# A change to a kernel

A Trainium2 kernel in raw Bass. Each change is traced through the code before it is run; then its result is given, and at the end why.

## The inputs

From the reference program:

~~~python
D_MODEL = 1024
BATCH = 1
SEQ = 1024
DEPTH = 2
N_MIXERS = 2
N_SB = (DEPTH + 1) // 2
N_MLA = DEPTH // 2
HEAD_DIM = 64
N_SB_HEADS = 12
N_MLA_HEADS = 12
MLA_Q_RANK = 768
MLA_KV_RANK = 256
MLA_NOPE = 64
MLA_ROPE = 32
MLA_QK = MLA_NOPE + MLA_ROPE
MLA_V = 64
N_MEM = 256
N_MEM_HEADS = 4
MEM_HEAD_DIM = 64
MEM_Q = N_MEM_HEADS * MEM_HEAD_DIM
MIX_WIDTH = N_SB_HEADS * HEAD_DIM + MEM_Q
SB_IN = 3 * N_SB_HEADS * HEAD_DIM + MEM_Q
MLA_IN = MLA_Q_RANK + MLA_KV_RANK + MLA_ROPE + MEM_Q
D_FF = -(-8 * D_MODEL // (3 * 256)) * 256
Q_BLOCK = 128
ROPE_THETA = 10000.0
EPS = 1e-6
kernel_name = "hybrid_stickbreak_mla_memory_swiglu"
_drawn_inputs = setup_inputs
def setup_inputs(seed: int = 0) -> dict:
    key = jax.random.key(seed)
    ks = iter(jax.random.split(key, 32))
    def w(shape, fan_in, extra=1.0):
        return jax.random.normal(next(ks), shape, jnp.float32) * (fan_in ** -0.5) * extra
    def gain(shape):
        return 1.0 + 0.05 * jax.random.normal(next(ks), shape, jnp.float32)
    res_scale = (2.0 * DEPTH) ** -0.5
    x = jax.random.normal(next(ks), (BATCH, SEQ, D_MODEL), jnp.float32)
    mem = jax.random.normal(next(ks), (BATCH, N_MEM, D_MODEL), jnp.float32)
    offset = jax.random.randint(next(ks), (BATCH, 1), 0, 1024, dtype=jnp.int32)
    positions = offset + jnp.arange(SEQ, dtype=jnp.int32)[None, :]
    return {
        "x": x,
        "mem": mem,
        "positions": positions,
        "ln_attn": gain((DEPTH, D_MODEL)),
        "w_out": w((DEPTH, MIX_WIDTH, D_MODEL), MIX_WIDTH, res_scale),
        "ln_mem": gain((DEPTH, D_MODEL)),
        "w_mem_kv": w((DEPTH, D_MODEL, 2 * MEM_Q), D_MODEL),
        "g_qn_mem": gain((DEPTH, MEM_HEAD_DIM)),
        "g_kn_mem": gain((DEPTH, MEM_HEAD_DIM)),
        "ln_ffn": gain((DEPTH, D_MODEL)),
        "w_ffn_gu": w((DEPTH, D_MODEL, 2 * D_FF), D_MODEL),
        "w_ffn_down": w((DEPTH, D_FF, D_MODEL), D_FF, res_scale),
        "sb_w_in": w((N_SB, D_MODEL, SB_IN), D_MODEL),
        "mla_w_in": w((N_MLA, D_MODEL, MLA_IN), D_MODEL),
        "mla_q_norm": gain((N_MLA, MLA_Q_RANK)),
        "mla_w_q_up": w((N_MLA, MLA_Q_RANK, N_MLA_HEADS * MLA_QK), MLA_Q_RANK),
        "mla_kv_norm": gain((N_MLA, MLA_KV_RANK)),
        "mla_w_kv_up": w((N_MLA, MLA_KV_RANK, N_MLA_HEADS * (MLA_NOPE + MLA_V)), MLA_KV_RANK),
        "mla_g_qn": gain((N_MLA, MLA_QK)),
        "mla_g_kn": gain((N_MLA, MLA_QK)),
    }
def setup_inputs(seed=0):
    import zlib
    import numpy as np
    out = dict(_drawn_inputs(seed))
    spreads = {}
    factors = {'ln_attn': 3.249,
     'ln_mem': 8.0,
     'g_qn_mem': 8.0,
     'g_kn_mem': 8.0,
     'mla_q_norm': 8.0,
     'mla_kv_norm': 8.0,
     'mla_g_qn': 8.0,
     'mla_g_kn': 8.0}
    for name, (base, spread) in spreads.items():
        noise = np.random.default_rng([zlib.crc32(name.encode()), seed]).standard_normal(out[name].shape)
        drawn = base * np.exp(spread * noise) if base else spread * noise
        out[name] = __import__('jax').numpy.asarray(drawn.astype(out[name].dtype))
    for name, factor in factors.items():
        out[name] = (out[name] * factor).astype(out[name].dtype)
    return out
~~~

## The kernel

This version passes the check below. Parts that the changes do not touch are left out, as marked.

~~~python
from contextlib import ExitStack
import concourse.bass as bass
import numpy as np
from concourse import mybir
P = 128
F32 = mybir.dt.float32
F32R = mybir.dt.float32r
I32 = mybir.dt.int32
ALU = mybir.AluOpType
ACT = mybir.ActivationFunctionType
AX = mybir.AxisListType.X
D = 1024
S = 1024
ND, NS = D // P, S // P
HALF = 512
DEPTH = 2
HD = 64
HEADS = 12
PAIRS = HEADS // 2
NOPE, ROPE = 64, 32
QK = NOPE + ROPE
Q_RANK, KV_RANK = 768, 256
MEM, MEM_HEADS = 256, 4
MEM_Q = MEM_HEADS * HD
FF = 2816
NF = FF // P
SB_Q = HEADS * HD
# ... lines 28 to 32 left out
CONST_AT = HT_AT + 2 * ND * S * 4
WORK_AT = CONST_AT + 5 * 1024
X_AT = 229344 - NS * D * 4
class Memory:
    def __init__(self, nc, at, end):
        self.nc, self.at, self.end = nc, at, end
    def __call__(self, name, shape, dtype=F32):
        size = int(np.prod(shape[1:])) * 4
        t = self.nc.alloc_sbuf_tensor_at(name, shape, dtype, offset=self.at)
        self.at += (size + 31) // 32 * 32
# ... lines 43 to 51 stand in the diff
    def __exit__(self, *exc):
        super().__exit__(*exc)
        if exc[0] is None:
            self.nc.clear_and_free_semaphores(self.semaphores)
            self.nc.all_engine_barrier()
# ... lines 57 to 62 left out
class Constants:
    def __init__(self, k, sem):
        self.k, self.t = k, [k["ident"], k["tmp_strict"], k["tmp_causal"], k["tmp_upper"], k["tmp_lower"]]
        self.filled, self.made, self.copied = sem("const_filled"), sem("const_made"), sem("const_copied")
# ... lines 67 to 74 left out
    def on_vector(self, dve):
# ... lines 76 to 79 left out
            if name == "strict":
                dve.tensor_copy(self.k[name][:, P:2 * P], self.t[n][:])
# ... lines 82 to 88 stand in the diff
    NH = ND // 2
    NU = NF
# ... lines 91 to 96 left out
    small = Memory(nc, WORK_AT + 104 * KB, WORK_AT + 104 * KB + 512)
# ... lines 98 to 153 left out
    QUARTERS = ((0, 0), (0, 1), (1, 0), (1, 1))
    LAST = NU - 1
# ... lines 156 to 162 stand in the diff
        (g_in, w_hi_done, w_lo_done, o_hi_done, o_lo_done, w_used, made, mixed, squared, root, inverse, normed, turned,
         b_raw_done, t1_made, t2_made, t3_made, t4_made, x_out) = (
# ... lines 165 to 171 left out
                             "hid_done"))
        left_out = {n: sem(f"left_out_{n}") for n in LEFT}
# ... lines 174 to 182 stand in the diff
        block = ctx.enter_context(nc.Block())
        def pairs(eng, step):
# ... lines 185 to 201 left out
        def wait_used(eng, g):
            p, i = divmod(g, NC)
            if i == NC - 1:
                eng.wait_ge(dn_made, 4 * (p + 1))
            else:
                eng.wait_ge(dn_used, (NC - 1) * p + i + 1)
        @block.sync
        def _(sp):
# ... lines 210 to 232 left out
            def load_left(g):
                p, i = divmod(g, NC)
                name = DOWN[p][0]
                if g >= RING:
                    sp.wait_ge(a_lo_done, g - RING + 1)
# ... lines 238 to 244 left out
            def load_down(g):
                p, i = divmod(g, NC)
                load_left(g)
                if p < 3:
                    if g >= RING:
                        sp.wait_ge(wd_hi_done, g - RING + 1)
# ... lines 251 to 256 left out
            def store(r, c, p, n):
                rows, cols = quarter(r, c)
# ... lines 259 to 271 stand in the diff
            sp.dma_start(w_raw[0][:, HALF:D], w_out[0:P, HALF:D]).then_inc(w_in[2], 16)
            for c in range(1, ND):
                if c >= 2:
                    sp.wait_ge(w_lo_done, w_split(c - 2))
                sp.dma_start(w_raw[c % 2][:], w_out[c * P:(c + 1) * P, :]).then_inc(w_in[c % 2], 16)
# ... lines 277 to 279 left out
            for t in range(NS):
                sp.dma_start(x[:, t, :], x_dram[t * P:(t + 1) * P, :]).then_inc(x_in[t], 16)
            with nc.allow_non_contiguous_dma("gain"):
                sp.dma_start(gcol[:], gain_columns(gain)).then_inc(g_in, 16)
            def keep_x(t):
                sp.wait_ge(mixed, 2 * (t + 1))
                sp.dma_start(x_att[t * P:(t + 1) * P, :], x[:, t, :]).then_inc(x_out, 16)
# ... lines 287 to 304 left out
            for g in range(RING, NDOWN):
# ... lines 306 to 312 left out
                for m in range(4):
                    for (r, c), at in (((0, 0), 5 + 2 * m), ((0, 1), 23 + m), ((1, 1), 27 + m), ((1, 0), 33 + m)):
                        if g == at:
                            t, cols = 4 * r + m, quarter(r, c)[1]
                            sp.dma_start(x[:, t, cols], x_att[t * P:(t + 1) * P, cols]).then_inc(x_back[r, c], 16)
# ... lines 318 to 321 left out
                if early and g == 5 * NC + 6:
                    sp.wait_ge(summed["t4"], NC)
                    early.load(nc, sp)
                if early and g == 6 * NC + 1:
                    early.load_weights(nc, sp, 3)
                    early.load_gains(nc, sp)
            store(1, 1, 5, 2)
# ... lines 329 to 335 stand in the diff
                u = 2 * i + b
# ... lines 337 to 352 left out
            def shear(i, n, first):
# ... lines 354 to 360 left out
                if n >= 2:
                    pool.wait_ge(sheared, 4 * i + (1, 3)[n - 2])
                if name in mixed_hid:
                    pool.wait_ge(left_out[name], 16 * i + 16)
                pool.tensor_tensor(out, left, right, op).then_inc(sheared, 1)
# ... lines 366 to 776 left out
        def _(pe):
# ... lines 778 to 832 left out
            def mix_part(n, c, first, last):
                t, half = n // 2, n % 2
                cols, rows = slice(half * HALF, (half + 1) * HALF), slice(t % 4 * P, (t % 4 + 1) * P)
# ... lines 836 to 889 left out
                step(i, False, False)
# ... lines 891 to 896 stand in the diff
                 query_scale=None):
        self.nc, self.k, self.jobs, self.causal, self.ring = nc, k, jobs, causal, ring
        self.keys_of, self.blocks_of, self.scores, self.values, self.store = keys_of, blocks_of, scores, values, store
        self.p = [[rows_mem(f"{tag}_p{n}_{i}", [P, keys_of(4 * jobs[n][1] + i)]) for i in range(4)] for n in range(ring)]
# ... lines 901 to 906 left out
        self.o_tmp = mem(f"{tag}_o_tmp", [HD, HALF])
        self.o_out = [mem(f"{tag}_o_out{s}", [HD, HALF]) for s in range(2)]
# ... lines 909 to 911 left out
        (self.scores_made, self.raw_max, self.nmax_done, self.exp_done, self.inv_done, self.rows_done,
         self.turned, self.hi_done, self.split_done, self.pv_made, self.tmp_done, self.out_done) = (
# ... lines 914 to 920 stand in the diff
        if plan is None:
# ... lines 922 to 924 left out
        def score_up_to(count):
            nonlocal made
            while made < count:
                exp_up_to(made)
                row_up_to(made - 1)
                steps.append(("S", made // 4, made % 4))
# ... lines 931 to 1014 left out
    def act(self, act, steps, turn=0, extra=None):
        for kind, *step in steps:
            if kind == "P":
                n, i = step
                s, keys = 4 * n + i, self.keys_of(4 * self.jobs[n % self.nj][1] + i)
# ... lines 1020 to 1044 left out
    def dve(self, dve, steps, turn=0, extra=None, ready=None):
        for kind, *step in steps:
            if kind == "S":
                n, i = step
                s, keys = 4 * n + i, self.keys_of(4 * self.jobs[n % self.nj][1] + i)
# ... lines 1050 to 1080 left out
            elif kind == "E":
                n = step[0]
                dve.wait_ge(self.tmp_done, turn * self.nj + n + 1)
                dve.wait_ge(self.stored[n % 2], 16 + 16 * (turn * (self.nj // 2) + n // 2))
                dve.tensor_tensor(self.o_out[n % 2][:], self.o_ps[n % len(self.o_ps)][0:HD, :], self.o_tmp[:],
# ... lines 1086 to 1088 left out
    def begin(self, sp):
        for s in (self.pv_made, self.out_done):
            sp.sem_inc(s, 1)
        for s in self.stored:
            sp.sem_inc(s, 16)
    def sync(self, sp, turn=0):
# ... lines 1095 to 1103 stand in the diff
    return ap.unsqueeze(1).broadcast_to([P, n, w])
class MemoryTiles:
    PIECES = 4
    def __init__(self, nc, tag, raws):
        KB = 1024
        def place(name, at, shape, dtype=F32, base=WORK_AT):
            return Memory(nc, base + int(at * KB), 229344)(f"{tag}_{name}", shape, dtype)
        self.xn, self.junk = place("xn", 0, [P, 4, D]), place("junk", 16, [P, D])
        self.early_junk = place("early_junk", 100, [P, D])
        self.mem_x = place("mem_x", 22, [P, MEM // P, D], F32, HT_AT)
        self.raw = [place(f"raw{n}", at, [P, 2, 2 * MEM_Q], F32, base) for n, (base, at) in enumerate(raws)]
        self.wkv_hi = [place(f"wkv_hi{n}", at, [P, 2, 2 * MEM_Q], F32R) for n, at in enumerate((52, 56, 60, 72))]
        self.wkv_lo = [place(f"wkv_lo{n}", at, [P, 2, 2 * MEM_Q], F32R) for n, at in enumerate((76, 80, 84, 88))]
        self.wq_raw = place("wq_raw", 44, [P, ND, MEM_Q])
        self.wq_hi, self.wq_lo = place("wq_hi", 64, [P, ND, MEM_Q], F32R), place("wq_lo", 92, [P, ND, MEM_Q], F32R)
        small = Memory(nc, WORK_AT + 104 * KB, X_AT)
        self.ss, self.std, self.rstd = (small(f"{tag}_{n}", [P, NS]) for n in ("ss", "std", "rstd"))
        self.mss, self.mstd, self.mrstd = (small(f"{tag}_{n}", [P, MEM // P]) for n in ("mss", "mstd", "mrstd"))
        self.gcol, self.mcol = small(f"{tag}_gcol", [P, ND]), small(f"{tag}_mcol", [P, ND])
        self.small = small
class EarlyMemory:
    def __init__(self, tiles, mem_dram, w_kv, ln, ln_mem):
        self.m, self.mem_dram, self.ln, self.ln_mem = tiles, mem_dram, ln, ln_mem
        self.rows = w_kv.rearrange("(c p) n -> p c n", p=P)
    def enter(self, sem):
        self.m_in, self.w_in = [sem(f"em_in{t}") for t in range(2)], [sem(f"ew_in{n}") for n in range(4)]
# ... lines 1130 to 1163 left out
    def upper_weights(self, act, n):
        act.wait_ge(self.w_in[n], 16)
# ... lines 1166 to 1182 left out
        dve.wait_ge(self.root, 1)
        dve.reciprocal(self.m.rstd[:, 0:4], self.m.std[:, 0:4]).then_inc(self.inverse, 1)
# ... lines 1185 to 1191 stand in the diff
    NM = MEM // P
    NKH, NB, RING = NM * MEM_HEADS, MEM_Q // P, 3
# ... lines 1194 to 1197 left out
    k_hh = place("k_hh", 28, [P, MEM_HEADS, MEM], F32R)
    k_ll = place("k_ll", 32, [P, MEM_HEADS, MEM], F32R)
    v = place("v", 36, [P, NM, MEM_HEADS, 2 * HD], F32R)
# ... lines 1201 to 1212 left out
    with Phase(nc) as ctx:
        sem = lambda n: ctx.semaphore(f"{tag}_{n}")
        x_in = [sem(f"x_in{t}") for t in range(NS)] if x_dram is not None else None
        m_in, w_in, wq_in = [sem(f"m_in{t}") for t in range(NM)], [sem(f"w_in{n}") for n in range(4)], sem("wq_in")
# ... lines 1217 to 1226 left out
        constants = None if early else Constants(k, sem)
# ... lines 1228 to 1230 left out
        turns = [(a, t) for a in range(2) for t in range(NM)]
# ... lines 1232 to 1239 left out
        def _(sp):
            if not early:
                for t in range(NM):
                    sp.dma_start(mem_x[:, t, :], mem_dram[t * P:(t + 1) * P, :]).then_inc(m_in[t], 16)
                for t in range(4):
                    sp.dma_start(x[:, t, :], x_dram[t * P:(t + 1) * P, :]).then_inc(x_in[t], 16)
                for n in range(4):
                    sp.dma_start(m.raw[n][:], kv_rows[:, 2 * n:2 * n + 2, :]).then_inc(w_in[n], 16)
                with nc.allow_non_contiguous_dma("gains"):
                    sp.dma_start(m.mcol[:], gain_columns(ln_mem)).then_inc(col_in, 16)
                    sp.dma_start(m.gcol[:], gain_columns(ln)).then_inc(col_in, 16)
                for t in range(4, NS):
                    sp.dma_start(x[:, t, :], x_dram[t * P:(t + 1) * P, :]).then_inc(x_in[t], 16)
            sp.dma_start(m.wq_raw[:], q_rows).then_inc(wq_in, 16)
            sp.dma_start(gk[:], g_k.partition_broadcast(P)).then_inc(g_in, 16)
# ... lines 1255 to 1260 stand in the diff
                constants.on_pool(pool)
                for n in range(4):
# ... lines 1263 to 1422 left out
        def _(pe):
# ... lines 1424 to 1436 left out
            def project(u, c):
# ... lines 1438 to 1443 left out
                cols = slice(b * P, (b + 1) * P)
# ... lines 1445 to 1502 left out
    mem = Memory(nc, WORK_AT + 40 * KB, WORK_AT + 71 * KB)
    with Phase(nc) as ctx:
        jobs = [(h, half) for h in range(MEM_HEADS) for half in range(2)]
# ... lines 1506 to 1518 stand in the diff
        rq_of = lambda n: rq[:].rearrange("p (t h) -> p t h", h=MEM_HEADS)[:, 4 * jobs[n][1]:4 * jobs[n][1] + 4, jobs[n][0]]
        four_of = lambda ap: ap.rearrange("p (i m) -> p i m", m=MEM)
        block = ctx.enter_context(nc.Block())
        @block.sync
        def _(sp):
            ahead.load(sp)
            for n, (h, half) in enumerate(jobs):
                sp.wait_ge(out_done, n + 1)
                sp.dma_start(ot_dram[SB_Q + h * HD:SB_Q + (h + 1) * HD, half * HALF:(half + 1) * HALF],
# ... lines 1528 to 1535 stand in the diff
                for i in ahead.at.get(n, ()):
                    ahead.lower(pool, i)
                work.pool(pool, n)
# ... lines 1539 to 1611 left out
        def _(dve):
# ... lines 1613 to 1629 left out
            def out(n):
                dve.wait_ge(tmp_done, n + 1)
                if n >= 2:
                    dve.wait_ge(stored[n % 2], 16 * (n // 2))
                dve.tensor_tensor(o_out[n % 2][:], o_ps[0:HD, :], o_tmp[:], ALU.add).then_inc(out_done, 1)
# ... lines 1635 to 1637 left out
            for n in range(NJ):
                work.dve(dve, 2 * n)
                if n + 1 < NJ:
                    inverses(n + 1)
                if n + 2 < NJ:
                    maxima(n + 2)
                lower(n)
                work.dve(dve, 2 * n + 1)
# ... lines 1646 to 1651 stand in the diff
        self.count = len(sources)
    def enter(self, ctx, tag):
        self.loaded = [ctx.semaphore(f"{tag}_loaded{n}") for n in range(self.count)]
        self.hi_done, self.lo_done = ctx.semaphore(f"{tag}_hi_done"), ctx.semaphore(f"{tag}_lo_done")
# ... lines 1656 to 1667 left out
class StickTiles:
    def __init__(self, nc, tag):
        def place(name, at, shape, dtype=F32):
            return Memory(nc, WORK_AT + int(at * 1024), 229344)(f"{tag}_{name}", shape, dtype)
        self.stage = [place(f"{n}32", 4 * i, [P, S]) for i, n in enumerate("qkv")]
        self.q_st, self.k_hh = place("q_st", 12, [P, 2, S], F32R), place("k_hh", 20, [P, 2, S], F32R)
        self.k_ll, self.v = place("k_ll", 128, [P, 2, S], F32R), place("v", 71, [P, NS, 2, HD])
        self.raw = [place(f"raw{i}", 92 + 4 * i, [P, ND, P]) for i in range(3)]
        self.w_hi = [place(f"w_hi{i}", 104 + 4 * i, [P, ND, P], F32R) for i in range(3)]
        self.w_lo = [place(f"w_lo{i}", 116 + 4 * i, [P, ND, P], F32R) for i in range(3)]
    def stage_out(self, dve, what, half, bank):
        dst, cols = self.stage["qkv".index(what)], slice(half * HALF, (half + 1) * HALF)
# ... lines 1680 to 1682 left out
    def upper_half(self, dve, half, part):
        cols = slice(half * HALF, (half + 1) * HALF)
# ... lines 1685 to 1693 left out
    def upper_keys(self, act, half, part):
        cols, r = slice(half * HALF, (half + 1) * HALF), slice((part - 1) * HD, part * HD)
# ... lines 1696 to 1698 left out
    def lower_half(self, dve, half, part):
        cols = slice(half * HALF, (half + 1) * HALF)
# ... lines 1701 to 1709 left out
    def repeat_lower(self, dve, half, h):
        cols = slice(half * HALF, (half + 1) * HALF)
# ... lines 1712 to 1717 left out
class FirstPair:
    UNITS = [("q", 1), ("k", 1), ("v", 1), ("q", 0), ("k", 0), ("v", 0)]
    def __init__(self, tiles, ahead, ht, bank, sources):
        self.t, self.ahead, self.ht, self.bank, self.sources = tiles, ahead, ht, bank, sources
        self.pe_at = {3 + i: (i // 2, i % 2) for i in range(12)}
        self.dve_at = {4: [0], 6: [1], 7: ["h0"], 8: [2], 9: ["h1"], 10: [3], 11: ["h2"], 12: [4], 13: ["h3"], 14: [5]}
    def enter(self, ctx, tag):
        self.filled, self.emptied, self.split_hi, self.lowered, self.next_hi, self.next_lo = (
            ctx.semaphore(f"{tag}_{n}") for n in ("filled", "emptied", "split_hi", "lowered", "next_hi", "next_lo"))
# ... lines 1727 to 1746 left out
    def pe(self, pe, at):
        if at in self.pe_at:
# ... lines 1749 to 1752 left out
            i, cols = "qkv".index(what), slice(half * HALF, (half + 1) * HALF)
# ... lines 1754 to 1777 left out
class LatentKeys:
    def __init__(self, nc, tag, ahead, wk, ht, bank):
        KB = 1024
        self.ahead, self.wk, self.ht, self.bank, self.tag = ahead, wk, ht, bank, tag
        self.k32 = Memory(nc, WORK_AT + int(129.5 * KB), 229344)(f"{tag}_k32", [P, NS, KV_RANK])
        self.k_rope = Memory(nc, WORK_AT + 128 * KB, 229344)(f"{tag}_k_rope", [P, NS, ROPE])
        self.pe_at = {3: 0, 5: 1, 7: 2, 9: 3, 11: 4, 13: 5, 14: 6, 15: 7}
        self.dve_at = {4: (0,), 6: (1,), 8: (2,), 10: (3,), 12: (4,), 14: (5,), 15: (6, 7)}
    def enter(self, ctx, tag):
        self.made, self.copied = ctx.semaphore(f"{tag}_k_made"), ctx.semaphore(f"{tag}_k_copied")
# ... lines 1788 to 1795 left out
    def unit(self, pe, t):
# ... lines 1797 to 1799 left out
        for c in range(ND):
            if t == 0:
                pe.wait_ge(self.ahead.lo_done, c + 1)
            last = product3(pe, self.bank[:, 0:width], self.ht["hi"][:, c, r], self.ht["lo"][:, c, r],
# ... lines 1804 to 1806 left out
        if at in self.pe_at:
            self.unit(pe, self.pe_at[at])
    def dve(self, dve, at):
        for t in self.dve_at.get(at, ()):
# ... lines 1811 to 1817 stand in the diff
    raw, w_hi, w_lo = tiles.raw, tiles.w_hi, tiles.w_lo
    NA, NR, NW, NZ = 4, 6, 3, 6
    above = Memory(nc, WORK_AT + 136 * 1024, 229344)
# ... lines 1821 to 1825 left out
    o_out = [(mem if s else high)(f"{tag}_o_out{s}", [P, HALF]) for s in range(2)]
# ... lines 1827 to 1847 left out
    HEADS = heads_through[-1]
# ... lines 1849 to 1879 left out
    with Phase(nc) as ctx:
        sem = lambda n: ctx.semaphore(f"{tag}_{n}")
        w_in = [sem(f"w_in{i}") for i in range(3)]
        w_hi_done = [sem(f"w_hi_done{i}") for i in range(3)]
        w_lo_done = [sem(f"w_lo_done{i}") for i in range(3)]
        (filled, emptied, split_hi, split_done, scores_made, abs_done, exp_done, soft_done, sp_done, run_added,
         run_hi_done, run_split, sums_made, weight_done, pv_made, out_done, lowered, keys_hi) = (
# ... lines 1887 to 1893 stand in the diff
                eng.wait_ge(sem, n)
        def pairs(eng, step):
            for g in range(PAIRS - 1):
                for t in range(NB):
                    step(t, g, False)
            for t in range(NB + LAG_PV + 1):
                step(t, PAIRS - 1, True)
        def use_count(use, g):
            return UN * g + F0 + (0 if g == PAIRS - 1 else order.index(use))
        @block.sync
        def _(sp):
            def load(i, g):
                sp.dma_start(raw[i][:], rows[:, :, g * P + i * SB_Q:g * P + i * SB_Q + P]).then_inc(w_in[i], 16)
            def store(g):
                for n, c in enumerate((1, 0)):
                    sp.wait_ge(out_done, 2 * g + n + 1)
                    sp.dma_start(ot_dram[g * P:(g + 1) * P, c * HALF:(c + 1) * HALF], o_out[n][:]).then_inc(stored[n], 16)
            for done, count in ((filled, F0 - 1), (emptied, F0 - 1), (split_hi, 1), (lowered, 3), (split_done, 1), (keys_hi, 2)):
                sp.sem_inc(done, count)
            for i in range(3):
                sp.sem_inc(w_in[i], 32)
                sp.sem_inc(w_hi_done[i], 2 if i < 2 else 1)
                sp.sem_inc(w_lo_done[i], 2 if i < 2 else 1)
            for g in range(PAIRS):
                for i in range(3):
                    if g + 2 < PAIRS:
                        sp.wait_ge(w_lo_done[i], g + 2)
# ... lines 1921 to 1927 stand in the diff
                pool.wait_ge(w_hi_done[i], g + 1)
# ... lines 1929 to 1949 left out
        def _(act):
            def upper(i, g):
                act.wait_ge(w_in[i], 16 * (g + 1))
                act.activation(w_hi[i][:], raw[i][:], ACT.Copy).then_inc(w_hi_done[i], 1)
            def values(half):
                tiles.values(act, half, bank).then_inc(emptied, 1)
# ... lines 1956 to 2093 left out
        def _(pe):
            def project(what, half, chunks, g, bank=bank):
                i, cols = "qkv".index(what), slice(half * HALF, (half + 1) * HALF)
# ... lines 2097 to 2181 left out
                beside(t, g, last)
            turn(1)
# ... lines 2184 to 2189 stand in the diff
ROUND = 1.5 * 2.0**23
PI_IN = 3.1415925
def latent_weights(nc, tag):
    mem = Memory(nc, WORK_AT, WORK_AT + 27 * 1024)
# ... lines 2194 to 2200 stand in the diff
    pos_i, pos = over(f"{tag}_pos_i", [P, NS], I32), over(f"{tag}_pos", [P, NS])
    freq, gq, gk = over(f"{tag}_freq", [P, H]), over(f"{tag}_gq", [P, QK]), over(f"{tag}_gk", [P, ROPE])
# ... lines 2203 to 2212 left out
    turns = [(g, c) for g in range(2) for c in range(NK)]
    units = [(b, half) for b in range(NQ) for half in range(2)]
    columns = lambda half: slice(half * HALF, (half + 1) * HALF)
    with Phase(nc) as ctx:
        sem = lambda n: ctx.semaphore(f"{tag}_{n}")
# ... lines 2218 to 2226 left out
        def _(sp):
# ... lines 2228 to 2231 left out
            with nc.allow_non_contiguous_dma("gains and positions"):
                sp.dma_start(pos_i[:], positions.rearrange("b (t p) -> p (b t)", p=P)).then_inc(rope_in, 16)
                sp.dma_start(gcol[:, 0:NQ], gain_columns(q_gain)).then_inc(g_in, 16)
                sp.dma_start(gcol[:, NQ:], gain_columns(kv_gain)).then_inc(g_in, 16)
            sp.dma_start(gq[:], g_q.partition_broadcast(P)).then_inc(rope_in, 16)
            sp.dma_start(gk[:], g_k[NOPE:QK].partition_broadcast(P)).then_inc(rope_in, 16)
# ... lines 2238 to 2243 stand in the diff
                pool.wait_ge(wq_hi_done, b - 1)
                pool.tensor_tensor(wq_lo[b % 2][:], wq_raw[b % 2][:], as_f32(wq_hi[b % 2][:]), ALU.subtract).then_inc(wq_lo_done, 1)
# ... lines 2246 to 2256 left out
        def _(dve):
# ... lines 2258 to 2261 left out
            def lower_query(u):
                b, half = units[u]
                dve.wait_ge(q_hi, u + 1)
                dve.scalar_tensor_tensor(cq["lo"][:, b, columns(half)], psum[u % 4][:], gcol[:, b:b + 1],
                                         as_f32(cq["hi"][:, b, columns(half)]), ALU.mult, ALU.subtract).then_inc(q_lo, 1)
            def lower(n):
                g, c = turns[n]
                dve.wait_ge(hi_done, n + 1)
                dve.scalar_tensor_tensor(ckv["lo"][:, c, columns(g)], psum[6 + n % 2][:], gcol[:, NQ + c:NQ + c + 1],
                                         as_f32(ckv["hi"][:, c, columns(g)]), ALU.mult, ALU.subtract).then_inc(lo_done, 1)
# ... lines 2272 to 2403 left out
def latent_heads(nc, tag, k, w_q_up, w_kv_up, g_k, cq, ckv, table, k_rot, k_ss, q_eps, at, psum, ot_dram):
    mem = Memory(nc, at, 229344)
    low = Memory(nc, HT_AT, CONST_AT)
    NQ, NK = Q_RANK // P, KV_RANK // P
    G, HT, H = NS * 2, NS // 2, ROPE // 2
# ... lines 2409 to 2426 left out
    tiles = lambda n: slice(HT * n, HT * (n + 1))
# ... lines 2428 to 2443 left out
    with Phase(nc) as ctx:
        def scores(pe, h, tile, out):
            rows, keys = slice(tile * P, (tile + 1) * P), (tile + 1) * P
            for at_key in range(0, keys, HALF):
                cols = slice(at_key, min(at_key + HALF, keys))
# ... lines 2449 to 2451 left out
        at_ = Attend(nc, ctx, f"{tag}a", low, psum, k, halves,
# ... lines 2453 to 2456 left out
        sem = lambda n: ctx.semaphore(f"{tag}_{n}")
# ... lines 2458 to 2482 left out
        def _(sp):
# ... lines 2484 to 2498 left out
            with nc.allow_non_contiguous_dma("gains"):
                sp.dma_start(gcol[0:NOPE, 0:1], g_k[0:NOPE].unsqueeze(1)).then_inc(g_in, 16)
            load(1)
            with sp.Fori(0, PAIRS - 2) as g:
                load(g + 2)
                at_.sync(sp, g)
            for h in range(2):
                sp.wait_ge(wq_lo[h], PAIRS)
                load_queries(h, PAIRS - 1)
            sp.wait_ge(wk_lo, PAIRS)
# ... lines 2509 to 2515 stand in the diff
                pool.wait_ge(v_hi, n + 1)
# ... lines 2517 to 2659 left out
        def _(dve):
# ... lines 2661 to 2668 left out
            def prepare(dve, what, g):
# ... lines 2670 to 2702 left out
                elif kind == "kturn":
# ... lines 2704 to 2706 left out
                    cols = columns(half)
# ... lines 2708 to 2720 left out
        def _(pe):
# ... lines 2722 to 2801 left out
            at_.pe(pe, opening, 0, lambda pe, what, g: prepare(pe, what, 0), ready)
            for unit in FIRST_UNITS[-4:]:
                released(unit, 0)
            at_.pe(pe, at_.first_steps, 0, lambda pe, what, g: prepare(pe, what, g + 1), ready, values_ready)
# ... lines 2806 to 2811 stand in the diff
        psum = {b: banks[:, b, :] for b in range(8)}
        psum["pair"] = [banks[:, 2 * i:2 * i + 2, :].rearrange("p a b -> p (a b)") for i in range(2)]
        x_mid = nc.dram_tensor("x_mid", (S, D), F32, kind="Internal").ap()
        ot_dram = nc.dram_tensor("attention_out_t", (D, S), F32, kind="Internal").ap()
        x_att = nc.dram_tensor("x_att", (S, D), F32, kind="Internal").ap()
        a_dram = nc.dram_tensor("hidden_rows", (7 * FF // 2, HALF), F32, kind="Internal").ap()
        k, mem = {}, Memory(nc, CONST_AT, WORK_AT)
# ... lines 2819 to 2821 left out
        mem = Memory(nc, WORK_AT, X_AT)
        for n in ("strict", "causal", "upper", "lower"):
            k["tmp_" + n] = mem("tmp_" + n, [P, P])
        mem = Memory(nc, HT_AT, CONST_AT)
        ht = {h: mem(f"ht_{h}", [P, ND, S], F32R) for h in ("hi", "lo")}
# ... lines 2827 to 2832 stand in the diff
            w_in = (a["sb_w_in"] if layer == 0 else a["mla_w_in"])[0]
            q_mem_at = w_in.shape[1] - MEM_Q
            chunks = w_in.rearrange("(c p) n -> p c n", p=P)
            if layer == 0:
                tiles = StickTiles(nc, f"{tag}s")
                ahead = Ahead(*([t[:] for t in kind] for kind in (tiles.raw, tiles.w_hi, tiles.w_lo)),
                              [chunks[:, :, i * SB_Q:i * SB_Q + P] for i in range(3)], {0: [0], 1: [1], 2: [2]})
                work = FirstPair(tiles, ahead, ht, psum[7], [chunks[:, :, P + i * SB_Q:2 * P + i * SB_Q] for i in range(3)])
            else:
                weights = latent_weights(nc, f"{tag}i")
                place = lambda n, at, dt=F32: Memory(nc, WORK_AT + at * 1024, 229344)(f"{tag}i_{n}", [P, ND, P], dt)
                wq_ring = ([place(f"wq_raw{i}", 92 + 4 * i) for i in range(2)], [place(f"wq_hi{i}", 100 + 4 * i, F32R) for i in range(2)],
                           [place(f"wq_lo{i}", 108 + 4 * i, F32R) for i in range(2)])
                ahead = Ahead(*([t[:, c, :] for c in range(ND)] + [w[:] for w in ws] for t, ws in zip(weights, wq_ring)),
                              [chunks[:, c, Q_RANK:Q_RANK + KV_RANK + ROPE] for c in range(ND)] +
# ... lines 2848 to 2857 stand in the diff
                ckv = {h: mem(f"ckv_{h}", [P, KV_RANK // P, S], F32R) for h in ("hi", "lo")}
                k_rot = mem("k_rot", [P, NS, ROPE])
                k_ss, q_eps = mem("k_ss", [P, NS]), mem("q_eps", [P, NS])
# ... lines 2861 to 2874 stand in the diff
def kernel(**inputs):
# ... lines 2876 to 2889 left out
~~~

## The check

Each version is built for the chip and then run in the instruction-level simulator with its race detector on. The run must end, and the outputs must be finite and agree with the reference within bounds. A version can fail by a data race, a semaphore race, a deadlock, NaN or inf, wrong values, a read of memory that it has not written, or a refusal by the build. The simulator fills memory that was never written with NaN and refuses most reads of bytes that still belong to an earlier tile. The race detector takes semaphore waits and drains, with what follows from them, as order. Queue order serves between TensorE's matmuls and transposes, except in the row-tile case below; on another engine it does not order a compute instruction's write after an earlier compute instruction's read, whatever the distance. It also counts as data races, when nothing orders them, two engines on one PSUM bank and 32-partition quadrant, reads included; two matmuls from different row tiles of one tiling mode into one bank and quadrant; and two Pool instructions in which different Q7 cores both read or both write the same 16 partitions, the cores being counted from each operand's start partition. A wait on an engine's compute instruction covers its earlier compute instructions. Most reads of SBUF or PSUM bytes last written under another tensor's name are refused, padding included.

## Change 1, to the kernel above

~~~diff
--- before.py
+++ after.py
@@ -43,9 +43,9 @@
         assert self.at <= self.end, (name, self.at, self.end)
         return t
 class Phase(ExitStack):
-    def __init__(self, nc):
+    def __init__(self, nc, kept=()):
         super().__init__()
-        self.nc, self.semaphores = nc, []
+        self.nc, self.semaphores = nc, list(kept)
     def semaphore(self, name):
         self.semaphores.append(self.nc.alloc_semaphore(name))
         return self.semaphores[-1]
@@ -82,7 +82,7 @@
         last.then_inc(self.copied, 1)
 def gain_columns(gain):
     return gain.rearrange("(c p) -> p c", p=P)
-def project_and_swiglu(nc, tag, k, x, x_dram, x_att, a_dram, ot_dram, w_out, gain, w_gu, w_down, psum, store_to, early):
+def project_and_swiglu(nc, tag, k, x, x_dram, x_att, a_dram, ot_dram, w_out, gain, w_gu, w_down, psum, store_to, early, heads_stored, heads_count, kept):
     KB = 1024
     def place(name, at, shape, dtype=F32, base=WORK_AT, end=X_AT):
         return Memory(nc, base + int(at * KB), end)(f"{tag}_{name}", shape, dtype)
@@ -156,7 +156,8 @@
     def hidden(q):
         fq, h = QUARTERS[q]
         return hid[:, fq, h * HALF:(h + 1) * HALF]
-    with Phase(nc) as ctx:
+    x_stored = nc.alloc_semaphore(f"{tag}_x_stored")
+    with Phase(nc, () if early else kept + [x_stored]) as ctx:
         sem = lambda n: ctx.semaphore(f"{tag}_{n}")
         x_in = [sem(f"x_in{t}") for t in range(NS)]
         w_in, o_in = [sem(f"w_in{s}") for s in range(3)], [sem(f"o_in{s}") for s in range(6)]
@@ -174,9 +175,9 @@
         a_in = [sem(f"a_in{r}") for r in range(RING)]
         x_back = {(r, c): sem(f"x_back{r}{c}") for r in range(2) for c in range(2)}
         d_in = {n: [sem(f"{n}_in{r}") for r in range(RING)] for n in ("b11", "b21", "b22", "b12")}
-        sheared, a_hi_done, a_lo_done, wd_hi_done, wd_lo_done, dn_used, dn_made, d1_done, added, stored = (
+        sheared, a_hi_done, a_lo_done, wd_hi_done, wd_lo_done, dn_used, dn_made, d1_done, added = (
             sem(n) for n in ("sheared", "a_hi_done", "a_lo_done", "wd_hi_done", "wd_lo_done", "dn_used", "dn_made", "d1_done",
-                             "added", "stored"))
+                             "added"))
         summed = {n: sem(f"{n}_summed") for n in ("t1", "t2", "t3", "t4")}
         if early:
             early.enter(sem)
@@ -259,13 +260,16 @@
                 for m in range(4):
                     t = 4 * r + m
                     sp.wait_ge(added, nth_add[p, m, n])
-                    sp.dma_start(store_to[t * P:(t + 1) * P, cols], x[:, t, cols]).then_inc(stored, 16)
+                    sp.dma_start(store_to[t * P:(t + 1) * P, cols], x[:, t, cols]).then_inc(x_stored, 16)
             for name in ("s1", "s2", "s3", "s4"):
                 sp.sem_inc(left_out[name], 16)
             def load_rows(q):
                 r, c = divmod(q, ND)
                 if q >= 6:
                     sp.wait_ge(o_lo_done, q - 5)
+                if q == PAIRS - 1:
+                    for stored in heads_stored:
+                        sp.wait_ge(stored, heads_count)
                 sp.dma_start(o_raw[q % 6][:], ot_dram[c * P:(c + 1) * P, r * HALF:(r + 1) * HALF]).then_inc(o_in[q % 6], 16)
             sp.dma_start(w_raw[0][:, 0:HALF], w_out[0:P, 0:HALF]).then_inc(w_in[0], 16)
             load_rows(0)
@@ -329,7 +333,8 @@
             store(1, 0, 6, 0)
             if early:
                 early.loaded(sp)
-            sp.wait_ge(stored, 16 * 4 * 4)
+            else:
+                sp.wait_ge(x_stored, 16 * 4 * 4)
         @block.gpsimd
         def _(pool):
             def sums(i, b, first):
@@ -891,6 +896,7 @@
             step(NU // 2 - 1, False, True)
             for g in range(NDOWN):
                 down(g)
+    return x_stored
 class Attend:
     def __init__(self, nc, ctx, tag, mem, psum, k, jobs, keys_of, blocks_of, causal, scores, values, store,
                  rows_mem, ring, score_banks, out_banks=(6, 7), plan=None, extras={}, lag=1, wrap=False, low_mem=None,
@@ -914,7 +920,7 @@
             ctx.semaphore(f"{tag}_{n}") for n in (
                 "scores_made", "raw_max", "nmax_done", "exp_done", "inv_done", "rows_done", "turned",
                 "hi_done", "split_done", "pv_made", "tmp_done", "out_done"))
-        self.stored = [ctx.semaphore(f"{tag}_stored{s}") for s in range(2)]
+        self.stored = [nc.alloc_semaphore(f"{tag}_stored{s}") for s in range(2)]
         self.ns, self.nj = 4 * len(jobs), len(jobs)
         self.first = [sum(blocks_of(half) for _, half in jobs[:n]) for n in range(len(jobs) + 1)]
         self.nt = self.first[-1]
@@ -1095,9 +1101,8 @@
         for n, (h, half) in enumerate(self.jobs):
             sp.wait_ge(self.out_done, 1 + turn * self.nj + n + 1)
             sp.dma_start(self.store(h, half, turn), self.o_out[n % 2][:]).then_inc(self.stored[n % 2], 16)
-    def finish(self, sp, turns=1):
-        for s in range(2):
-            sp.wait_ge(self.stored[s], 16 + 16 * turns * (self.nj // 2))
+    def stores(self, turns):
+        return 16 + 16 * turns * (self.nj // 2)
 def wide(ap, n, w):
     return ap.unsqueeze(2).broadcast_to([P, n, w])
 def rows_of(ap, n, w):
@@ -1185,7 +1190,7 @@
     def normalise(self, act, t, x):
         act.wait_ge(self.inverse, 1)
         act.activation(self.m.xn[:, t, :], x[:, t, :], ACT.Copy, scale=self.m.rstd[:, t:t + 1]).then_inc(self.normed, 1)
-def memory_heads(nc, tag, k, m, early, x, x_dram, ln, mem_dram, ln_mem, w_kv, g_q, g_k, w_q, ht, psum, ot_dram, ahead, work):
+def memory_heads(nc, tag, k, m, early, x, x_dram, ln, mem_dram, ln_mem, w_kv, g_q, g_k, w_q, ht, psum, ot_dram, ahead, work, x_stored):
     KB = 1024
     def place(name, at, shape, dtype=F32):
         return Memory(nc, WORK_AT + int(at * KB), X_AT)(f"{tag}_{name}", shape, dtype)
@@ -1255,6 +1260,8 @@
             with nc.allow_non_contiguous_dma("gains"):
                 for a in range(2):
                     sp.dma_start(gq[a * HD:(a + 1) * HD, 0:1], g_q.unsqueeze(1)).then_inc(g_in, 16)
+            if x_stored is not None:
+                sp.wait_ge(x_stored, 16 * 4 * 4)
         @block.gpsimd
         def _(pool):
             if not early:
@@ -1506,13 +1513,15 @@
         NJ, NP = len(jobs), 4
         p = [mem(f"{tag}a_p{s}", [P, 4, MEM]) for s in range(2)]
         pt_hi, pt_lo = [mem(f"{tag}a_pt_hi{s}", [P, HALF], F32R) for s in range(NP)], [mem(f"{tag}a_pt_lo{s}", [P, HALF], F32R) for s in range(NP)]
-        o_tmp, o_out = mem(f"{tag}a_o_tmp", [HD, HALF]), [mem(f"{tag}a_o_out{s}", [HD, HALF]) for s in range(2)]
+        o_tmp = mem(f"{tag}a_o_tmp", [HD, HALF])
+        top = Memory(nc, WORK_AT + (116 if early else 67) * KB, 229344)
+        o_out = [top(f"{tag}a_o_out{s}", [HD, HALF]) for s in range(2)]
         raw_nmx, nmx, rsum, rinv = ([mem(f"{tag}a_{n}{s}", [P, 4]) for s in range(2)] for n in ("raw_nmx", "nmx", "rsum", "rinv"))
         sem = lambda n: ctx.semaphore(f"{tag}a_{n}")
         scores_made, raw_max, nmax_done, exp_done, inv_done, rows_done, turned, hi_done, split_done, pv_made, tmp_done, out_done = (
             sem(n) for n in ("scores_made", "raw_max", "nmax_done", "exp_done", "inv_done", "rows_done", "turned", "hi_done",
                              "split_done", "pv_made", "tmp_done", "out_done"))
-        stored = [sem(f"stored{s}") for s in range(2)]
+        stored = [nc.alloc_semaphore(f"{tag}a_stored{s}") for s in range(2)]
         ahead.enter(ctx, f"{tag}n")
         work.enter(ctx, f"{tag}w")
         s_ps, t_ps, o_ps = psum["pair"], [psum[4], psum[5]], psum[6]
@@ -1528,8 +1537,6 @@
                              o_out[n % 2][:]).then_inc(stored[n % 2], 16)
                 work.sp(sp, n)
             work.arrived(sp)
-            for s in range(2):
-                sp.wait_ge(stored[s], 16 * (NJ // 2))
         @block.gpsimd
         def _(pool):
             for n in range(NJ):
@@ -1646,6 +1653,7 @@
                 if n:
                     out(n - 1)
             out(NJ - 1)
+    return stored
 class Ahead:
     def __init__(self, raw, hi, lo, sources, at):
         self.raw, self.hi, self.lo, self.sources, self.at = raw, hi, lo, sources, at
@@ -1811,7 +1819,7 @@
             dve.wait_ge(self.made, t + 1)
             dve.tensor_copy(self.k32[:, t, :], self.bank[:, 0:KV_RANK])
             dve.tensor_copy(self.k_rope[:, t, :], self.bank[:, KV_RANK:KV_RANK + ROPE]).then_inc(self.copied, 1)
-def stick_breaking(nc, tag, k, w_in_dram, ht, psum, ot_dram, tiles):
+def stick_breaking(nc, tag, k, w_in_dram, ht, psum, ot_dram, tiles, memory_stored):
     mem = Memory(nc, WORK_AT + 28 * 1024, WORK_AT + 71 * 1024)
     high = Memory(nc, WORK_AT + 75 * 1024, WORK_AT + 92 * 1024)
     q_st, k_hh, k_ll, v, stage = tiles.q_st, tiles.k_hh, tiles.k_ll, tiles.v, tiles.stage
@@ -1887,7 +1895,7 @@
             sem(n) for n in ("filled", "emptied", "split_hi", "split_done", "scores_made", "abs_done", "exp_done",
                              "soft_done", "sp_done", "run_added", "run_hi_done", "run_split", "sums_made",
                              "weight_done", "pv_made", "out_done", "lowered", "keys_hi"))
-        stored = [sem(f"stored{s}") for s in range(2)]
+        stored = [nc.alloc_semaphore(f"{tag}_stored{s}") for s in range(2)]
         block = ctx.enter_context(nc.Block())
         def wait(eng, sem, n):
             if n > 0:
@@ -1921,7 +1929,7 @@
                         load(i, g + 2)
                 store(g)
             for s in range(2):
-                sp.wait_ge(stored[s], 16 * PAIRS)
+                sp.wait_ge(memory_stored[s], 16 * MEM_HEADS)
         @block.gpsimd
         def _(pool):
             def lower(i, c, g):
@@ -2184,6 +2192,7 @@
             scores(0)
             scores(1)
             pairs(pe, step)
+    return stored
 TWO_PI = 6.283185307179586
 TURN = (6.28125, float(np.float32(np.int64(0.0019353071795864769 * 2**22) / 2.0**22)))
 TURN += (float(np.float32(TWO_PI - TURN[0] - TURN[1])),)
@@ -2194,7 +2203,7 @@
     width = KV_RANK + ROPE
     return (mem(f"{tag}_wk_raw", [P, ND, width]), mem(f"{tag}_wk_hi", [P, ND, width], F32R),
             mem(f"{tag}_wk_lo", [P, ND, width], F32R))
-def latent_inputs(nc, tag, k, w_dram, q_gain, kv_gain, positions, g_q, g_k, ht, cq, ckv, table, k_rot, k_ss, q_eps, at, psum, keys, ring):
+def latent_inputs(nc, tag, k, w_dram, q_gain, kv_gain, positions, g_q, g_k, ht, cq, ckv, table, k_rot, k_ss, q_eps, at, psum, keys, ring, memory_stored):
     H = ROPE // 2
     NQ, NK = Q_RANK // P, KV_RANK // P
     over = Memory(nc, at, WORK_AT + 92 * 1024)
@@ -2238,6 +2247,8 @@
             for b in range(4, NQ):
                 sp.wait_ge(wq_lo_done, b - 3)
                 load(b)
+            for s in range(2):
+                sp.wait_ge(memory_stored[s], 16 * MEM_HEADS)
         @block.gpsimd
         def _(pool):
             def lower_weights(b):
@@ -2509,7 +2520,6 @@
             load_keys(PAIRS - 1)
             for g in range(PAIRS - 2, PAIRS):
                 at_.sync(sp, g)
-            at_.finish(sp, PAIRS)
         @block.gpsimd
         def _(pool):
             def lower_values(h, n):
@@ -2806,6 +2816,7 @@
             with pe.Fori(1, PAIRS - 1) as g:
                 at_.pe(pe, at_.steps, g, lambda pe, what, g: prepare(pe, what, g + 1), ready, values_ready)
             at_.pe(pe, at_.closing, PAIRS - 1, None, ready, values_ready)
+    return at_.stored, at_.stores(PAIRS)
 def build(nc, a, out):
     with ExitStack() as ctx:
         banks = ctx.enter_context(nc.psum_tensor("banks", [P, 8, HALF], F32))
@@ -2827,6 +2838,7 @@
         x = Memory(nc, X_AT, 229344)("x", [P, NS, D])
         memory = [MemoryTiles(nc, f"l{layer}m", [(base, at) for at in places]) for layer, (base, places) in
                   enumerate(((WORK_AT, (92, 96, 64, 68)), (HT_AT, (30, 34, 38, 30))))]
+        kept, x_stored = [], None
         for layer in range(DEPTH):
             tag = f"l{layer}"
             x_dram = a["x"].rearrange("b s d -> (b s) d") if layer == 0 else x_mid
@@ -2848,10 +2860,10 @@
                               [chunks[:, :, b * P:(b + 1) * P] for b in range(2)],
                               {0: range(4), 1: range(4, 8), 3: [8], 5: [9]})
                 work = LatentKeys(nc, f"{tag}i", ahead, weights, ht, psum[7])
-            memory_heads(nc, f"{tag}m", k, memory[layer], layer > 0, x, x_dram if layer == 0 else None, a["ln_attn"][layer], a["mem"][0], a["ln_mem"][layer], a["w_mem_kv"][layer], a["g_qn_mem"][layer],
-                         a["g_kn_mem"][layer], w_in[:, q_mem_at:], ht, psum, ot_dram, ahead, work)
+            memory_stored = memory_heads(nc, f"{tag}m", k, memory[layer], layer > 0, x, x_dram if layer == 0 else None, a["ln_attn"][layer], a["mem"][0], a["ln_mem"][layer], a["w_mem_kv"][layer], a["g_qn_mem"][layer],
+                         a["g_kn_mem"][layer], w_in[:, q_mem_at:], ht, psum, ot_dram, ahead, work, x_stored)
             if layer == 0:
-                stick_breaking(nc, f"{tag}s", k, w_in, ht, psum, ot_dram, tiles)
+                heads_stored, heads_count = stick_breaking(nc, f"{tag}s", k, w_in, ht, psum, ot_dram, tiles, memory_stored), 16 * PAIRS
             else:
                 mem = Memory(nc, WORK_AT, 229344)
                 cq = {h: mem(f"cq_{h}", [P, Q_RANK // P, S], F32R) for h in ("hi", "lo")}
@@ -2861,14 +2873,16 @@
                 table = mem("rope_table", [P, S])
                 latent_inputs(nc, f"{tag}i", k, w_in[:, 0:q_mem_at], a["mla_q_norm"][0], a["mla_kv_norm"][0],
                               a["positions"], a["mla_g_qn"][0], a["mla_g_kn"][0], ht, cq, ckv, table, k_rot,
-                              k_ss, q_eps, mem.at, psum, work, wq_ring)
-                latent_heads(nc, f"{tag}a", k, a["mla_w_q_up"][0], a["mla_w_kv_up"][0], a["mla_g_kn"][0],
+                              k_ss, q_eps, mem.at, psum, work, wq_ring, memory_stored)
+                heads_stored, heads_count = latent_heads(nc, f"{tag}a", k, a["mla_w_q_up"][0], a["mla_w_kv_up"][0], a["mla_g_kn"][0],
                              cq, ckv, table, k_rot, k_ss, q_eps, mem.at, psum, ot_dram)
-            project_and_swiglu(nc, f"{tag}f", k, x, x_dram, x_att, a_dram, ot_dram, a["w_out"][layer], a["ln_ffn"][layer],
+            kept += memory_stored + heads_stored
+            x_stored = project_and_swiglu(nc, f"{tag}f", k, x, x_dram, x_att, a_dram, ot_dram, a["w_out"][layer], a["ln_ffn"][layer],
                                a["w_ffn_gu"][layer], a["w_ffn_down"][layer], psum,
                                x_mid if layer == 0 else out.rearrange("b s d -> (b s) d"),
                                EarlyMemory(memory[1], a["mem"][0], a["w_mem_kv"][1], a["ln_attn"][1], a["ln_mem"][1])
-                               if layer == 0 else None)
+                               if layer == 0 else None, heads_stored, heads_count, kept)
+            kept.append(x_stored)
 _INS = ["x", "mem", "positions", "ln_attn", "w_out", "ln_mem", "w_mem_kv", "g_qn_mem", "g_kn_mem", "ln_ffn", "w_ffn_gu",
         "w_ffn_down", "sb_w_in", "mla_w_in", "mla_q_norm", "mla_w_q_up", "mla_kv_norm", "mla_w_kv_up", "mla_g_qn",
         "mla_g_kn"]
~~~

### Trace

1. The hunks in the diff's order:
 - `Phase.__init__` takes `kept`, semaphores added to its clear list.
 - `project_and_swiglu` gains `early, heads_stored, heads_count, kept`. `stored` becomes `x_stored`, allocated outside the phase.
 - `load_rows(5)` waits on the head stores. The final wait runs only without `early`, and `x_stored` is returned.
 - `Attend.stored` is allocated on `nc`; `finish` becomes `stores`.
 - `memory_heads` waits on `x_stored` in its first phase, moves `o_out` to 67 KB (layer 0) or 116 KB (layer 1), drops its end wait and returns `stored`.
 - `stick_breaking` and `latent_inputs` wait on `memory_stored`, 64 each.
 - `latent_heads` drops `finish`. `build` threads the names and `kept`.

2. Removed waits and their replacements.
 - Memory stores: NJ=8, so 16*(8//2)=64 on each semaphore. The new `16 * MEM_HEADS` is also 64.
 - Stick: `16 * PAIRS` = 96, with one store per `n` per pair, so it matches.
 - Attend: `begin` adds 16, and `stores(PAIRS)` is `16 + 16*6*(nj//2)`, the expression of the old `finish`.
 - x: four quarters of four stores of 16 make 256, matching both `x_stored` waits.
 Every count can be reached and demands every store.

3. Do the clears meet an unordered increment? Layer 0's FFN phase gets `()`. Before layer 1's call `kept` holds two memory and two head semaphores of layer 0, its x_stored, and four of layer 1; `kept + [x_stored]` makes ten. Each was waited at its full count on the sync queue: memory in stick or latent inputs, heads in `load_rows(5)`, layer 0's x in `memory_heads`, the last at the end of layer 1's FFN. The clear at that phase's exit follows. `kept.append` then adds only a name nobody clears again, so nothing is cleared twice.

4. Does `load_rows` read `ot_dram` too early? q=0..4 read rows of pairs 0..4 before the new wait at q = PAIRS-1 = 5. In `Attend`, unit n waits `stored[n % 2]` at `16 + 16 * (turn * (nj // 2) + n // 2)` before rewriting its buffer. Writing the first unit of each parity in turn 5 therefore requires all stores of turns 0..4 at full count. Each store of one parity is issued only after the former landed, so partial counts cannot mix. The barrier at phase exit carries that order on. Only pair 5 may be open, and q=5 waits for it. For stick, the analogous wait before reuse of `o_out` stands in left-out lines. Rows 6 and 7 are memory rows, waited in stick or latent inputs. q=8..15 follow q=5 in the queue.

5. Does anything read `x_mid` early? Layer 1's `memory_heads` has `x_dram` None, since x stays in SBUF. The first reader is the `x_in` load in layer 1's FFN, many phases after `sp.wait_ge(x_stored, 16 * 4 * 4)`, which ends the first phase of `memory_heads`. In that first phase x is only read, by stores, by ScalarE's squares and by `normalise`; printed tiles are placed with end `X_AT`, or in HT. `k32`, which may reach above, belongs to the second phase, after the wait and the exit barrier. No write over x under an open store is printed.

6. Do the moved `o_out` tiles fit? `mem` from 40 KB now holds p 8, pt_hi 8, pt_lo 8 and o_tmp 2 KB, plus eight small tiles of 32 bytes: 26 KB + 256 B, ending at 66.25 KB. `top` at 67 KB takes two times 2048 B and ends at 71 KB, exactly where stick's `v` begins. First-phase owners of those bytes (`raw2` at 64..68, `raw3` at 68, `wq_hi` at 64..72) belong to the earlier phase. DVE writes each `o_out` before the DMA reads it, under the same name.

7. Layer 1: 116..120 KB. The weight ring fills 92 to 116 KB, `k_rope` starts at 128, `k32` at 129.5. In `latent_inputs` `over` ends at 92 KB. cq 48, ckv 16, k_rot 1 and table 4 KB, with two small tiles, end near 69 KB. So no printed tile of that phase touches 116..120, and its sync queue waits 64 before `latent_heads` begins.

8. Layer 0: 67..71 KB lies inside stick's `mem` range, 28 to 71 KB, while the wait on `memory_stored` stands only at the end of stick's sync queue. Does stick write there first? That depends on how many bytes `mem` hands out; those tiles are in left-out lines (1821 to 1847). One printed fact is that `o_out[1]` comes from `mem`. If `mem` grows past 39 KB, a write there races with the last memory stores when nothing orders it after their reads. The printed lines do not show that; the placement at the very top of the range suits a `mem` that ends below 67 KB. This stays open.

9. Head `o_out` under the FFN. Stick's tiles sit in 28..71 and 75..92 KB, latent's `Attend` `o_out` in `low` (HT). Pair 5's stores may still read them when the FFN phase begins, since only `load_rows(5)` waits. Other engines could write FFN tiles there once `w_in[0]` lands. The FFN's placements (lines 91 to 96 and 98 to 153) are left out, so no overlap can be shown. This is the second open place.

10. Python and names: `stored` is returned from function scope in both functions. `at_` is bound inside the with block and remains afterwards. `for stored in heads_stored` binds a local in `load_rows`, and the old `stored` has no other printed use. The later allocations add about ten semaphores at most beyond a phase's own; the phase totals are not printed.

11. Weighing: counts, clears, layer 1's DRAM order and layer 1's placement close on printed lines. No failure follows from them. The riskiest access is the DMA read of layer 0's memory `o_out` at 67..71 KB under stick, closed at the latest at its end by `sp.wait_ge(memory_stored[s], 16 * MEM_HEADS)`; next is the head `o_out` under the FFN. If either overlaps and nothing orders the write after the store's read, a data race likely comes first. The forecast is a pass, held with moderate confidence.

Verdict before the run: it passes the check (chance of passing: 62 in 100).

### Result

The version passed the check.

## Why change 1 passed

A near version read memory that it had not written, or went out of bounds:

~~~text
RuntimeError: Attempt to read data for sbuf tensor l1ma_o_out1_12930 (id: 358) accessed memory that's potentially conflicting with
  - l1i_freq_13748 (line 41, 
~~~

From that version to this one:

~~~diff
--- before.py
+++ after.py
@@ -1514,5 +1514,7 @@
         p = [mem(f"{tag}a_p{s}", [P, 4, MEM]) for s in range(2)]
         pt_hi, pt_lo = [mem(f"{tag}a_pt_hi{s}", [P, HALF], F32R) for s in range(NP)], [mem(f"{tag}a_pt_lo{s}", [P, HALF], F32R) for s in range(NP)]
-        o_tmp, o_out = mem(f"{tag}a_o_tmp", [HD, HALF]), [mem(f"{tag}a_o_out{s}", [HD, HALF]) for s in range(2)]
+        o_tmp = mem(f"{tag}a_o_tmp", [HD, HALF])
+        top = Memory(nc, WORK_AT + (116 if early else 67) * KB, 229344)
+        o_out = [top(f"{tag}a_o_out{s}", [HD, HALF]) for s in range(2)]
         raw_nmx, nmx, rsum, rinv = ([mem(f"{tag}a_{n}{s}", [P, 4]) for s in range(2)] for n in ("raw_nmx", "nmx", "rsum", "rinv"))
         sem = lambda n: ctx.semaphore(f"{tag}a_{n}")
~~~

The change drops `sp.wait_ge(stored[s], 16 * (NJ // 2))` at the end of the memory attention phase, so its last stores may still be reading `o_out` when `latent_inputs` starts. That wait protected the old placement.

In the near version `o_out` came from `mem`: 40 KB plus `p` 8, `pt_hi` 8, `pt_lo` 8 and `o_tmp` 2 KB puts the pair at 66 to 70 KB, with `o_out1` at 68 to 70. In layer 1, cq (48), ckv (16), k_rot (1), two 32-byte tiles and a 4 KB table end at 69 KB + 64 bytes. There `over` begins; after `pos_i` and `pos`, `freq` takes 69 KB + 128 to + 192 bytes, inside `o_out1`. The message names this pair: `l1ma_o_out1` read, `l1i_freq` in conflict. The new wait on `memory_stored` stands only at the end of that phase's sync queue.

`top = Memory(nc, WORK_AT + (116 if early else 67) * KB, 229344)` moves layer 1's pair to 116 to 120 KB, above the ring's end at 116 and `over`'s limit of 92. The deciding rule, from the check and the message: bytes under an open store must not pass to another tile when nothing orders that tile's write after the store's read.

The trace in hindsight. The forecast was right. Step 7 decided it: nothing printed in `latent_inputs` touches 116 to 120 KB. It did not ask what the old place, 66 to 70 KB, would have met, so the near version's conflict went unnamed; step 11 ranked layer 0 as riskiest.

Step 1 is false at "gains `early, heads_stored, heads_count, kept`": `early` was already a parameter; three are new. The other counts hold on recount: 64, 96, 256, ten kept semaphores, 66.25 KB.

Step 5 is false at "printed tiles are placed with end `X_AT`, or in HT": `place` in `MemoryTiles` has the end 229344. Its conclusion holds by bytes, since the highest of those tiles, `early_junk`, ends at 104 KB, where `small` begins with the end `X_AT`. Step 9's ranges are those of stick's `mem` and `high`, which hold its `o_out`; stick also has tiles elsewhere, such as those from `above` at 136 KB.

Steps 8 and 9 rested on left-out lines, stick's `mem` and the FFN's placements. The pass settles both for this check: no race and no refused read was met there. On a chip, not run.

To carry over. When a wait on a store is moved into a later phase, list by bytes what that later phase places over the store's source tile before the new wait, separately for each layer.
